# A change to a kernel

A Trainium2 kernel in Tile. Each change is traced through the code before it is run; then its result is given, and at the end why.

## The inputs

From the reference program:

~~~python
D_MODEL = 2048
BATCH = 1
SEQ = 256
DEPTH = 1
GRID_W = 64
GM_GROUPS = 8
GM_HEAD = 128
GM_WIDTH = GM_GROUPS * GM_HEAD
CHUNK = 128
NA_HEADS = 16
NA_HEAD_DIM = 64
NA_WIDTH = NA_HEADS * NA_HEAD_DIM
NA_KR = 8
NA_KC = 16
N_BRANCH = 2
IN_COLS = 2 * GM_WIDTH + 3 * NA_WIDTH + N_BRANCH * D_MODEL
D_FF = 5504
CONV_W = 3
RMS_EPS = 1e-6
LN_EPS = 1e-5
NEG_INF = -1e30
kernel_name = "hybrid_gmlp_natten_convffn_encoder"
_drawn_inputs = setup_inputs
def setup_inputs(seed: int = 0) -> dict:
    key = jax.random.key(seed)
    ks = jax.random.split(key, 17)
    f32 = jnp.float32
    n = lambda k, s: jax.random.normal(k, s, f32)
    return {
        "x": n(ks[0], (BATCH, SEQ, D_MODEL)),
        "norm_mix": 1.0 + 0.1 * n(ks[1], (DEPTH, D_MODEL)),
        "w_in": n(ks[2], (DEPTH, D_MODEL, IN_COLS)) * D_MODEL ** -0.5,
        "gm_ln_g": 1.0 + 0.1 * n(ks[3], (DEPTH, GM_WIDTH)),
        "gm_ln_b": 0.01 * n(ks[4], (DEPTH, GM_WIDTH)),
        "gm_w_s": n(ks[5], (DEPTH, GM_GROUPS, CHUNK, CHUNK)) * CHUNK ** -0.5,
        "gm_b_s": 1.0 + 0.1 * n(ks[6], (DEPTH, GM_GROUPS, CHUNK)),
        "na_rpb": 0.5 * n(ks[7], (DEPTH, NA_HEADS, 2 * NA_KR - 1, 2 * NA_KC - 1)),
        "w_branch": n(ks[8], (DEPTH, GM_WIDTH + NA_WIDTH, D_MODEL)) * GM_WIDTH ** -0.5,
        "w_out": n(ks[9], (DEPTH, D_MODEL, D_MODEL)) * D_MODEL ** -0.5,
        "norm_ffn": 1.0 + 0.1 * n(ks[10], (DEPTH, D_MODEL)),
        "w_up": n(ks[11], (DEPTH, D_MODEL, 2 * D_FF)) * D_MODEL ** -0.5,
        "conv_k": n(ks[12], (DEPTH, CONV_W, 2 * D_FF)) * CONV_W ** -0.5,
        "conv_b": 0.01 * n(ks[13], (DEPTH, 2 * D_FF)),
        "w_down": n(ks[14], (DEPTH, D_FF, D_MODEL)) * D_FF ** -0.5,
        "norm_final": 1.0 + 0.1 * n(ks[15], (D_MODEL,)),
    }
def setup_inputs(seed=0):
    import zlib
    import numpy as np
    out = dict(_drawn_inputs(seed))
    spreads = {}
    factors = {'gm_ln_b': 8.0, 'conv_b': 8.0}
    for name, (base, spread) in spreads.items():
        noise = np.random.default_rng([zlib.crc32(name.encode()), seed]).standard_normal(out[name].shape)
        drawn = base * np.exp(spread * noise) if base else spread * noise
        out[name] = __import__('jax').numpy.asarray(drawn.astype(out[name].dtype))
    for name, factor in factors.items():
        out[name] = (out[name] * factor).astype(out[name].dtype)
    return out
~~~

## The kernel

This version passes the check below. Parts that the changes do not touch are left out, as marked.

~~~python
from contextlib import ExitStack
import concourse.bass as bass
import concourse.tile as tile
from concourse import mybir
from concourse._compat import with_exitstack
from concourse.masks import make_identity
F32 = mybir.dt.float32
BF16 = mybir.dt.bfloat16
F32R = mybir.dt.float32r
AF = mybir.ActivationFunctionType
OP = mybir.AluOpType
AX = mybir.AxisListType
PSUM = bass.MemoryType.PSUM
T = 256
D = 2048
NT = T // 128
KD = D // 128
GMW = 1024
GMG = 8
HEADS = 16
NAW = 1024
DFF = 5504
NF = DFF // 128
IN_COLS = 2 * GMW + 3 * NAW + 2 * D
U0, V0, Q0, K0, VA0, GA0, GB0 = 0, 1024, 2048, 3072, 4096, 5120, 7168
RPB_R, RPB_C = 15, 31
NEG = -1e30
ROWS = T // 64
NBLK = 4
WIN = 32
WIN0 = (0, 8, 24, 32)
HPG = 4
RUN = (ROWS - 1) * RPB_C + WIN
RMS_EPS = 1e-6
LN_EPS = 1e-5
LOAD_AHEAD = 5
SPLIT_AHEAD = 3
WAKE = 9
V_QUADS, V_ORDER = ((5,), (0, 1, 6, 7, 8, 9, 10, 11, 12, 13, 2, 3, 4, 5, 14, 15))
VA_QUADS, VA_ORDER = ((2, 4, 6), (6, 7, 0, 1, 2, 3, 10, 11, 4, 5, 14, 15, 12, 13, 8, 9))
X_TURN = ((0, 0), (3, 1), (4, 2), (5, 3), (1, 4), (2, 5), (6, 6), (7, 9))
SPLIT_TO = (2, 4, 4, 7, 8, 8, 11, 12, 12)
STATS_AT, NORM_AT, LN_AT, LATE_AT, ATTN_AT = ((7, 8, 10, 11, 13, 14, 15, 16), 17, 31, 33, 2)
LOAD_ROWS, LOAD_WS, LOAD_LN, LOAD_LATE = ((8, 11, 14, 17), 30, (24, 26, 28), 20)
GELU_AT = (21, 18)
X_SUMS = ((1, 5, 6), (2, 12, 13), (6, 18, 19))
GATE_KEPT, GATE_MADE = (1, 2, 6), (0, 3, 4)
GATE_QUADS = ((0, 1, 2, 4, 5, 6),) * 2
GATE_ORDER = ((2, 3, 0, 1, 4, 5, 10, 11, 12, 13, 6, 7, 8, 9, 14, 15), (8, 9, 6, 7, 12, 13, 14, 15, 2, 3, 0, 1, 4, 5, 10, 11))
GATE_SPLIT = ({0: (2, 4, 3), 3: (1, 2, 1)}, {3: (2, 2, 2), 0: (4, 2, 1)})
GATE_TILES = (0, 1, 2, 0, 1, 2, 2, 1, 0)
# ... lines 52 to 58 stand in the diff
OUT_QUADS = ((1, 2, 3, 4, 5),) * 2
OUT_ORDER = ((10, 11, 0, 1, 6, 7, 2, 3, 8, 9, 4, 5, 12, 13, 14, 15),) * 2
OUT_SET = 3
OUT_JOB = (10, (15, 15, 15, 15), (17, 20))
OUT_SPLIT = ({3: (16, 14), 4: (5, 5)}, {3: (12, 10), 4: (12, 10)})
TURN_X2 = (13, 1)
# ... lines 65 to 77 stand in the diff
@with_exitstack
def trunk_kernel(ctx, tc, x, x_t, vecs, w_in, ln_g, ln_b, w_st, b_s, rpb, w_branch, w_out, w_up, w_down,
                 norm_final, out):
    nc = tc.nc
    ctx.enter_context(tc.manual_schedule())
    def pool(name, side="left", bufs=1, space=None):
        kw = {} if space is None else {"space": space}
        st = ExitStack()
        p = st.enter_context(tc.tile_pool(name=name, bufs=bufs, side=side, reuse_waits="tile", **kw))
        return p, st
    def keep(name, side="left", bufs=1, space=None):
        p, st = pool(name, side, bufs, space)
        ctx.push(st)
        return p
    psum = keep("psum", bufs=8, space=PSUM)
    const = keep("const")
    wpool = keep("weights")
    tmp = keep("tmp")
    hpool = keep("hT")
    turns, turns_st = pool("turns")
    turns = {"p": turns}
    ypool, y_st = pool("yT", "right")
    junk = tmp.tile([128, 512], F32, name="junk")
    def bank():
        return psum.tile([128, 512], F32, name="bank")
    pieces = []
    def plan(src, row0, nk, blocks):
        first = len(pieces)
        for k in range(0, nk, 2):
            pieces.append((src, row0 + k * 128, min(2, nk - k), blocks, 128 * src.shape[-1]))
        return first
    def plan_wide(src, row0, order, c0):
        first = len(pieces)
        for k in order:
            pieces.append((src, row0 + k * 128, 2, (c0, 512, 1, 0), 512))
        return first
    raw, split_t = {}, {}
    whole, units, halved = {}, {}, set()
    n_loaded = [0]
    n_split = [0]
    def load_to(n):
        while n_loaded[0] < min(n, len(pieces)):
            i = n_loaded[0]
            n_loaded[0] += 1
            if i in preload:
                for f in preload[i]:
                    f()
            src, r0, kn, (c0, cn, nb, cs), step = pieces[i]
            if i in halved:
                kn = 1
            w = wpool.tile([128, 2, 512], F32, name="wraw", bufs=LOAD_AHEAD)
            ld = src.shape[-1]
            if i == 0:
                for k in range(kn):
                    nc.sync.dma_start(w[:, k, :cn], src[r0:r0 + 128, c0 + k * step:c0 + k * step + cn])
            elif nb == 1:
                nc.sync.dma_start(
                    w[:, :kn, :cn],
                    bass.AP(tensor=src.tensor, offset=src.offset + r0 * ld + c0,
                            ap=[[ld, 128], [step, kn], [1, cn]]))
            else:
                for b in range(nb):
                    nc.sync.dma_start(
                        w[:, :kn, b * cn:(b + 1) * cn],
                        bass.AP(tensor=src.tensor, offset=src.offset + r0 * ld + c0 + b * cs,
                                ap=[[ld, 128], [step, kn], [1, cn]]))
            raw[i] = w
            if i in whole:
                whole[i] = w
    def split_to(n):
        while n_split[0] < min(n, len(pieces)):
            i = n_split[0]
            n_split[0] += 1
            src, r0, kn, (c0, cn, nb, cs), step = pieces[i]
            w = raw.pop(i)
            if i == len(pieces) - 1:
                h, l = (ff["twice"].tile([128, 2, 512], F32R, name=n) for n in ("h13", "l13"))
            else:
                h = wpool.tile([128, 2, 512], F32R, name="whi", bufs=SPLIT_AHEAD + 1)
                l = wpool.tile([128, 2, 512], F32R, name="wlo", bufs=SPLIT_AHEAD + 1)
# ... lines 158 to 175 left out
    def at(i, f):
        tasks.setdefault(i, []).append(f)
# ... lines 178 to 230 left out
    def run_group(g, by_block=0):
# ... lines 232 to 235 left out
        for i in range(n0, n1 - by_block):
            begin(i)
            h, l = split_t.pop(i)
            if ps is None:
# ... lines 240 to 280 left out
    def sum_acts_at(i, j, box, pair, room, name, early=False):
# ... lines 282 to 316 left out
    def weight_sums(i, box, room, halves=False):
# ... lines 318 to 340 left out
    def run_wide(g, tail=0):
# ... lines 342 to 357 left out
        for i in range(n0, n1 - tail):
            begin(i)
            q, r = divmod(i - n0, 2)
            if C is None and q in quads:
                c = [bank() for _ in range(8)]
                P, C = [c[0], c[3], c[5], c[4]], [c[1:3], c[6:]]
            elif C is None:
# ... lines 365 to 373 left out
            if r == 0:
                if P is None:
# ... lines 376 to 461 left out
    def split_pair(p, dsts, gs):
        for kk in range(2):
            nc.scalar.activation(dsts[kk][:, 0, :], p[:, kk * T:(kk + 1) * T], AF.Copy,
                                 scale=1.0 if gs is None else gs[:, kk:kk + 1])
        for kk in range(2):
            hi, lo, v = dsts[kk][:, 0, :].bitcast(F32), dsts[kk][:, 1, :], p[:, kk * T:(kk + 1) * T]
            if gs is None:
# ... lines 469 to 496 left out
    def open_y():
# ... lines 498 to 505 left out
        at(Y_LATE, rest)
# ... lines 507 to 536 left out
    def ln_stats():
# ... lines 538 to 544 left out
        box = {}
        def squares(t):
            for c in range(2):
                nc.scalar.activation(junk, gm_pool["v"][t][:, c * 512:(c + 1) * 512], AF.Square,
                                     bias=nm[:, t:t + 1], accum_out=s4[:, t, c:c + 1])
# ... lines 550 to 553 left out
        def normal(t):
            v = gm_pool["v"][t]
            nc.scalar.activation(v, v, AF.Identity, scale=box["r"][:, t:t + 1], bias=nr[:, t:t + 1])
# ... lines 557 to 606 left out
    at_pool = {}
    def ev_va_sums(P, i):
        def go():
            va = at_pool["va"] = [first_room(n, F32) for n in ("t13", "t24")]
            at_pool["va4"] = [[v[:, c] for c in range(2)] for v in va]
            post_sums(P, at_pool["va4"], junk)
        at(i + 1, go)
    def ev_va(ps, i):
        add_sums(ps, at_pool["va4"])
        va = at_pool["va"]
# ... lines 617 to 619 left out
        def windows(r):
            for b in range(NBLK):
                c0 = (r % 2) * 64 + WIN0[b]
                nc.gpsimd.dma_start(at_pool["v"][r * WIN:(r + 1) * WIN, b, :],
# ... lines 624 to 632 left out
    def ev_qk(j):
        def done(ps, i):
# ... lines 635 to 638 left out
            def spread():
                rb = st1["rb"]
                q = at_pool["p"].tile([128, 2, T], F32, name="qp")
# ... lines 642 to 645 left out
                at_pool["qk", j] = (q, a)
# ... lines 647 to 649 left out
    def bias_start(i, g):
        A = at_pool["p"]
        runs = []
        def load(b, r):
# ... lines 654 to 661 left out
        def keep_window(b):
            t, half = divmod(b, 2)
            own = slice(half * 64, (half + 1) * 64)
            bias = at_pool["bias", g][own, t]
# ... lines 666 to 670 left out
            def select(dst, src, n, side):
                sign, base, k0, k1 = side
                nc.gpsimd.affine_select(out=dst[:, :, k0:k1], in_=src[:, :, k0:k1] if src is dst else src,
                                        pattern=[[0, n], [4 * sign, k1 - k0]], compare_op=OP.is_ge, fill=NEG,
                                        base=base + 4 * sign * k0, channel_multiplier=sign)
            for h in range(HPG):
                run = runs[t][own, h]
                select(bias[:, 2 * (h % 2) + h // 2].rearrange("p (i k) -> p i k", k=WIN),
                       bass.AP(tensor=run.tensor, offset=run.offset, ap=[run.ap[0], [RPB_C, ROWS], [1, WIN]]),
                       ROWS, sides[0])
            m = bias.rearrange("p h (i k) -> p (h i) k", k=WIN)
            select(m, m, HPG * ROWS, sides[1])
        def mask(t):
            if t == 0:
                at_pool["bias", g] = A.tile([128, NT, HPG, 128], F32, name="bias")
            for b in (2 * t, 2 * t + 1):
                keep_window(b)
        for n in range(NBLK * ROWS):
            at(i + n // 4, lambda n=n: load(*divmod(n, ROWS)))
        for t in range(NT):
            at(i + 6 + t, lambda t=t: mask(t))
    def attend(j, i):
        A = at_pool["p"]
        box = {}
        last = HEADS // 4 - 1
        def scores():
            q, a = at_pool.pop(("qk", j))
# ... lines 698 to 708 left out
            sc = A.tile([128, 2, NT, 256], F32, name="sc")
            bias = at_pool["bias", j].rearrange("p t (s m) n -> p s t (m n)", s=2)
            for s in range(2):
                nc.vector.scalar_tensor_tensor(sc[:, s], pp[s].rearrange("p (t n) -> p t n", t=NT), 0.125,
                                               bias[:, s], op0=OP.mult, op1=OP.add)
            mx = const.tile([128, 8], F32, name="mx", bufs=2)
            sm = const.tile([128, 8], F32, name="sm", bufs=2)
            w = sc.rearrange("p s t (m n) -> p (s t m) n", m=2)
# ... lines 717 to 720 left out
        def soft(ns):
            w, mx, sm = box["p"], box["mx"], box["sm"]
            for n in ns:
                nc.scalar.activation(w[:, n], w[:, n], AF.Exp, bias=mx[:, n:n + 1], accum_out=sm[:, n:n + 1])
# ... lines 725 to 738 left out
        def apply():
            pT = box["pT"]
            pp = bank()
            for m in range(2):
                for b in range(NBLK):
                    for s in range(2):
                        h, q = 4 * j + 2 * m + s, (b % 2) * 64
                        nc.tensor.matmul(pp[s * 64:(s + 1) * 64, m * T + b * 64:m * T + (b + 1) * 64],
                                         at_pool["v"][:, b, h * 64:(h + 1) * 64],
                                         pT[:, 4 * s + 2 * (b // 2) + m, q:q + 64],
                                         start=True, stop=True, skip_group_check=True)
            at_pool["done"] = at_pool.get("done", 0) + 2
# ... lines 751 to 754 left out
        def point():
            if j > 1:
                at_pool["apply", j - 2]()
            if j:
                at_pool["turn", j - 1]()
            scores()
        def behind():
            at_pool["apply", j - 1]()
            turn()
        at_pool["turn", j], at_pool["apply", j] = turn, apply
# ... lines 765 to 801 left out
    def ev_branch(br, j):
        def done(ps, i):
# ... lines 804 to 806 left out
            if br == 1:
# ... lines 808 to 813 left out
                at(i + 1 if j == 3 else g_m2[0][1] + TURN_LATE if j == 1 else i + 2, lambda: turn_m(j))
# ... lines 815 to 905 left out
    def ev_up(f0, nb):
        def done(ps, i):
# ... lines 908 to 916 left out
            def conv(b):
                c = []
                for u, ch in ((a[b], f0 + b), (a[n + b], NF + f0 + b)):
                    nc.vector.tensor_mul(u, u, rs["rb"])
                    v = ff["p"].tile([128, T], F32, name="tc", bufs=4)
                    nc.scalar.activation(v, u, AF.Identity, scale=ck[:, 1, ch:ch + 1], bias=ck[:, 3, ch:ch + 1])
# ... lines 923 to 929 left out
            def gate(b, g, v):
# ... lines 931 to 934 left out
                if b and (f0 // 2 in ff["kept"] or f0 // 2 in DOWN_LATE):
# ... lines 936 to 940 left out
            def sums_split():
                w = own["w"]
                if f0 // 2 in DOWN_LATE:
# ... lines 944 to 964 left out
    def square_columns(t, j, v=None):
        nc.scalar.activation(junk, columns_of(t, j) if v is None else v, AF.Square, accum_out=fin["ss"][:, t, j:j + 1])
# ... lines 967 to 969 left out
    def ev_down(ps, i):
# ... lines 971 to 976 left out
        def columns(j):
            for t in range(NT):
                at(i + SCALE_AT[2 * j + t], lambda t=t: scale_columns(t, j))
            at(i + SCALE_AT[2 * j + 1] + 3, fin["load"])
# ... lines 981 to 987 left out
    def finish(ps, t, c):
# ... lines 989 to 1012 left out
        nc.scalar.activation(q, ss, AF.Sqrt, scale=1.0 / D, bias=pt)
# ... lines 1014 to 1020 left out
        def scale(c0, c1, u=None):
            w = v[:, c0:c1]
            nc.vector.tensor_scalar(w, w if u is None else u, both, None, op0=OP.mult)
# ... lines 1024 to 1043 left out
    w_br, w_o, w_u, w_d = w_branch[0], w_out[0], w_up[0], w_down[0]
# ... lines 1045 to 1073 left out
    g_kept, x_kept = {}, {}
# ... lines 1075 to 1084 left out
    def kept_sums(pair, box):
        held = [s for p, s in gate_held.values() if p == pair]
# ... lines 1087 to 1091 left out
        o = sums_room(f"s{n}", F32R)
        nc.sync.dma_start(o.bitcast(F32), x_kept[pair])
        box["s"] = sums_of(o)
        gate_held[n] = pair, box["s"]
    g_gw = [wide(w_in2, 0, GATE_ORDER[br], (GA0, GB0)[br] + 1024, xt, GATE_QUADS[br], sums_room,
                 (ev_gate_sums(br), ev_gate_wide(br)), stored=kept_sums, lead=(2, 4)[br], behind=((), (0,))[br],
                 split=(GATE_SPLIT[br], split_read(g_kept, br, lambda pair, name: sums_room("k" + name, F32R), nc.sync)))
            for br in range(2)]
    g_m2 = [g_branch(br, j) for j in (2, 3) for br in range(2)]
    out_room = {n: f"h{m}" for m, n in enumerate(("s0", "s1", "s2", "s3", "h13", "l13", "h24", "l24"))}
    def out_sums_room(name, dt):
        if name in ("s0", "s1", "s2", "s3"):
            return hpool.tile([128, 2, 512], dt, name=out_room[name])
        return sums_room("l24" if name == "f" else name, dt)
    def split_ahead(src, kept, room, high, queue, pair, g, c0, load_at, adds, splits, later, raw=None, last=False):
        box = {}
        def load():
            w = box["w"] = (at_pool[raw] if raw else room()).tile([128, 4, 512], F32, name="tw")
            ld = src.shape[-1]
            queue.dma_start(w, bass.AP(tensor=src.tensor, offset=src.offset + pair * 256 * ld + c0,
                                           ap=[[ld, 128], [128 * ld, 2], [1, 1024]]))
        def add(d, a, b):
            w = box["w"]
            nc.vector.tensor_add(w[:, d], w[:, a], w[:, b])
        def split(c):
            w = box["w"][:, c:c + 2]
            h = box[c] = room().tile([128, 2, 512], F32R, name=high(c))
            nc.scalar.activation(h, w, AF.Copy)
            nc.vector.tensor_sub(w.bitcast(F32R), w, h.bitcast(F32))
        def write(c, n):
            for dst, v in zip(kept[pair, g][n], (box[c].bitcast(F32), box["w"][:, c:c + 2])):
                queue.dma_start(dst, v)
        at(load_at, load)
        for i, (d, a, b) in zip(adds, ((0, 0, 1), (1, 1, 3), (3, 0, 3), (2, 2, 3))):
            if last:
                at(i - 1, lambda i=i, d=d, a=a, b=b: at(i, lambda: add(d, a, b)))
            else:
                at(i, lambda d=d, a=a, b=b: add(d, a, b))
        for i, c, name in zip(splits, (0, 2), ("13", "24")):
            at(i, lambda c=c: split(c))
            at(i + later, lambda c=c, name=name: write(c, name))
    def split_rows(name, pair, g):
        return {m: [dram.tile([128, 2, 512], F32, name=f"{name}_{h}{m}_{pair}_{g}") for h in "hl"]
                for m in ("13", "24")}
    def out_split_tile(pair, name):
        if pair == OUT_SET:
            return hpool.tile([128, 2, 512], F32R, name=out_room[name])
        return rs["twice"].tile([128, 2, 512], F32R, name=name)
    t_kept = {}
    g_o = [wide(w_o, 0, OUT_ORDER[g], g * 1024, lambda k: mg["mT"][k], OUT_QUADS[g], sums_room,
                (ev_sums(2 * g, sums_room), ev_out(g)), m_sums, split=(OUT_SPLIT[g], split_read(t_kept, g, out_split_tile)), late=g == 0) for g in range(2)]
    dram = keep("dram", space=bass.MemoryType.DRAM)
    for n, (pair, g) in enumerate((pair, g) for g in range(2) for pair in OUT_SPLIT[g]):
        t_kept[pair, g] = split_rows("out", pair, g)
        i = g_at[2 * n][1]
        split_ahead(w_o, t_kept, lambda: at_pool["jobs"], lambda c: f"th{c}", nc.sync, pair, g, g * 1024, i + OUT_JOB[0], [i + a for a in OUT_JOB[1]],
                    [i + a for a in OUT_JOB[2]], 4, last=True)
    for n, (pair, br) in enumerate((pair, br) for br in range(2) for pair in GATE_SPLIT[br]):
        g_kept[pair, br] = split_rows("gate", pair, br)
        i, (a, b, c) = (g_at[2 * n][1], GATE_JOB) if n else (0, GATE_FIRST)
        split_ahead(w_in2, g_kept, lambda: at_pool["jobs"],
                    lambda c: f"th{c}", nc.sync, pair, br, (GA0, GB0)[br] + 1024, i + a, [i + k for k in b],
                    [i + k for k in c], 3, "jobs2" if n else "jobs")
    def keep_sums(q):
        nc.gpsimd.dma_start(x_kept[q], first_sums[2 * q]["tile"].bitcast(F32))
    for n, q in enumerate(GATE_KEPT):
        at(KEEP_AT[n], lambda q=q: keep_sums(q))
    for q in GATE_KEPT + GATE_MADE:
        x_kept[q] = dram.tile([128, 2, 512], F32, name=f"xsums{q}")
    def sums_job(q, i, j, tiles):
        box = {}
        def sums():
            w, box["o"] = tiles()
            box["w"], a = w, x_pairs[q]
            f = w[:, 0].rearrange("p (k t) -> p k t", k=2)
            nc.vector.tensor_add(f, a[:, :, 0, :].bitcast(F32), a[:, :, 1, :].bitcast(F32))
            act_blocks(w[:, 1], *(f[:, k, t * 128:(t + 1) * 128] for k in range(2) for t in range(2)))
        def split():
            w, o = box["w"], box["o"]
            nc.scalar.activation(o[:, 0], w[:, 1], AF.Copy)
# ... lines 1172 to 1178 stand in the diff
        t = at_pool["jobs2"].tile([128, 4, 512], F32, name="tw")
        return t[:, :2], t[:, 2:].bitcast(F32R)
    for q, i, j, w, o in GATE_SUMS:
        sums_job(q, i, j, lambda w=w, o=o: in_y((w, o)))
    sums_job(GATE_MADE[-1], g_at[8][1] + GATE_LATE, g_at[8][1] + GATE_LATE + 1, in_jobs)
    for n, q in enumerate(OUT_PAIRS):
        i = g_m2[0][1] + OUT_SUMS[n]
        at(i, lambda n=n, q=q: turned_sums(q, m_sums[2 * q]))
        at(i + 1, lambda n=n, q=q: act_sums_split(m_sums[2 * q], out_sums_room, f"s{n}"))
    g_up = []
    for f in range(0, NF, 2):
        nb = min(2, NF - f)
        g_up.append(stationary(w_u, 0, KD, f * 128, nb * 128, 2, DFF, lambda k: rs["h", k], ev_up(f, nb)))
    h_room = {n: f"h{i}" for i, n in enumerate(("t13", "t24", "h13", "h24", "l13", "l24", "s0", "s1"))}
    def down_room(name, dt):
        return hpool.tile([128, 2, 512], dt, name=h_room[name])
    def freed(pair):
        return ff["ap"][pair].rearrange("p a b t -> p a (b t)")
    def stored(pair, box):
        if pair in DOWN_LATE:
            o = freed(DOWN_LATE[pair][0])
            nc.gpsimd.dma_start(o.bitcast(F32), ff["late"][pair])
            box["s"] = sums_of(o)
            return
        first = "turn" not in ff
        n = ff["turn"] = -1 if first else (ff["turn"] + 1) % 3
        if first:
            o = three(down_room("l24", F32R))
        elif n == 2:
            o = ff["third"].tile([128, 2, 384], F32R, name="s2")
        else:
            o = three(down_room(f"s{n}", F32R))
        nc.gpsimd.dma_start(o.bitcast(F32), ff["kept"][pair])
        box["s"] = [(o[:, 0, n * 128:(n + 1) * 128], o[:, 1, n * 128:(n + 1) * 128]) for n in range(3)]
        box["s"].append((fourth(pair, 0), fourth(pair, 1)))
    def down_split_tile(pair, name):
        if pair in DOWN_LATE:
            return freed(DOWN_LATE[pair][1 + ("h13", "l13", "h24", "l24").index(name)])
        return ff["twice"].tile([128, 2, 512], F32R, name=name)
    d_kept = {}
    def down_order(g):
        kept = list(DOWN_ORDER if g else DOWN_PAIRS)
        free = [p for p in range(NF // 2) if p not in kept]
        pairs = [(kept if q in DOWN_QUADS[g] else free).pop(0) for q in range(NF // 2)]
        return tuple(2 * p + kk for p in pairs for kk in range(2)) + (NF - 1,)
    g_dn = [wide(w_d, 0, down_order(g), g * 1024, lambda k: ff["a"][k], DOWN_QUADS[g], down_room,
                 (ev_sums(2 * g, down_room), ev_down if g == 0 else finish), stored=stored,
                 ahead={p: n[0] for p, n in DOWN_LEADS[g].items()},
                 split=({p: DOWN_LEADS[g].get(p, (6, 6)) for p in (*DOWN_SPLIT, *(DOWN_LATE if g else ()))}, split_read(d_kept, g, down_split_tile))) for g in range(2)]
    ff["late"] = {p: dram.tile([128, 2, 512], F32, name=f"sums{p}") for p in DOWN_LATE}
    ff["kept"] = {p: dram.tile([128, 2, 384], F32, name=f"sums{p}") for p in DOWN_PAIRS}
    for p, turn in zip(DOWN_SPLIT, DOWN_JOBS):
        for g in range(2):
            d_kept[p, g] = split_rows("down", p, g)
            i = g_up[turn[g]][1]
            split_ahead(w_d, d_kept, lambda: ff["more"], lambda c: "so", nc.gpsimd, p, g, g * 1024, i, range(i + 6, i + 10), (i + 10, i + 12), 0)
# ... lines 1235 to 1241 stand in the diff
    preload[3] = [lambda: load_xt(2 * first_chunk + 1, 1)]
    for n, (c, _) in enumerate(X_TURN[2:]):
        preload.setdefault(n + 4, []).append(lambda c=c: load_xt(2 * c, 2))
    for n, i in enumerate(LOAD_ROWS):
        preload.setdefault(i, []).append(lambda n=n: load_x(512 * n, 512))
    at(0, lambda: x_split(0))
    at(0, lambda: split_to(1))
    at(1, lambda: x_split(2 * first_chunk))
    at(1, lambda: split_to(3))
    at(1, lambda: x_split(2 * first_chunk + 1))
    for c, i in X_TURN[2:]:
        at(i, lambda c=c: x_chunk(c))
    def x_stats(c, t):
        nc.scalar.activation(junk, xs[:, t, c * 512:(c + 1) * 512], AF.Square, accum_out=xsq[:, t, c:c + 1])
    for n, i in enumerate(STATS_AT):
        at(i, lambda n=n: x_stats(*divmod(n, 2)))
    at(NORM_AT, x_norm)
    at(LATE_AT, lambda: st1.__setitem__("rb", bcast_cols(st1["r"])))
    G, G_st = pool("gmlp", "right")
    gm_pool["p"] = G
    gm_pool["wsT"] = G.tile([128, GMG, 128], F32, name="wsT")
    gm_pool["g"] = G.tile([128, GMW], F32, name="lng")
    gm_pool["b"] = G.tile([128, GMW], F32, name="lnb")
    gm_pool["bs"] = G.tile([128, GMG, 128], F32, name="bsb")
    preload[LOAD_WS] = [load_ws]
    for n, (dst, src) in enumerate(((gm_pool["g"], ln_g), (gm_pool["b"], ln_b),
                                    (gm_pool["bs"].rearrange("p a b -> p (a b)"), b_s))):
        preload[LOAD_LN[n]] = [lambda dst=dst, src=src: nc.sync.dma_start(
            dst, bass.AP(tensor=src.tensor, offset=src.offset, ap=[[0, 128], [1, GMW]]))]
    preload.setdefault(LOAD_LATE, []).append(load_late)
    def open_attn():
        xin_st.close()
        A, at_pool["st"] = pool("attn")
        at_pool["p"] = A
        at_pool["v"] = A.tile([128, NBLK, NAW], F32, name="vw")
        bias_start(g_u[1][1] + 2, 0)
        at_pool["jobs"], at_pool["jobs_st"] = pool("jobs")
    at(g_u[0][1] + ATTN_AT, open_attn)
    run_wide(g_v)
    run_wide(g_va)
    for g in g_u:
        run_group(g)
    run_group(g_at[0])
    G_st.close()
    at_pool["jobs2"], jobs2_st = pool("jobs2")
    mg["p"], mg_st = pool("merge", "right")
    mg["fp"], f_st = pool("turned", "right")
    for g in g_at[1:]:
        run_group(g)
    run_group(g_m[0])
    assert at_pool["done"] == HEADS // 2
    jobs2_st.close()
    at_pool["jobs_st"].close()
    at_pool["st"].close()
    turns_st.close()
    open_m(0)
    s_room["p"], s_st = pool("sums")
    for g in g_m[1:]:
        run_group(g)
    for g in g_gw:
        run_wide(g)
    s_st.close()
    open_m(1)
    s_room["p"], s_room["st"] = pool("sums")
    for g in g_m2:
        run_group(g)
    rs["ss"] = const.tile([128, NT, 4], F32, name="ss_2")
    def open_x2():
        f_st.close()
        mg_st.close()
        y_st.close()
        xp, xp_st = pool("x2", "right")
        ctx.push(xp_st)
        rs["x2"] = xp.tile([128, NT, D], F32, name="x2")
        rs["twice"], rs["twice_st"] = pool("twice")
        for j in range(4):
            at(g_o[0][1] + (2 if j < 2 else 9), lambda j=j: load_residual(j))
    at(g_o[0][1] + 2, open_x2)
    for g in g_o:
        run_wide(g)
# ... lines 1322 to 1358 left out
    fin["load"] = load_fin
# ... lines 1360 to 1395 left out
~~~

## The check

Each version is built for the chip and then run in the instruction-level simulator with its race detector on. The run must end, and the outputs must be finite and agree with the reference within bounds. A version can fail by a data race, a semaphore race, a deadlock, NaN or inf, wrong values, a read of memory that it has not written, or a refusal by the build. The simulator fills memory that was never written with NaN and refuses most reads of bytes that still belong to an earlier tile. Tile gives a tile its slot at its first write; tiles of one tag take their slots in the order in which the code first writes them, while other ready work may be reordered; a deadlock over slots is found when the kernel is built. The race detector takes semaphore waits and drains, with what follows from them, as order. Queue order serves between TensorE's matmuls and transposes, except in the row-tile case below; on another engine it does not order a compute instruction's write after an earlier compute instruction's read, whatever the distance. It also counts as data races, when nothing orders them, two engines on one PSUM bank and 32-partition quadrant, reads included; two matmuls from different row tiles of one tiling mode into one bank and quadrant; and two Pool instructions in which different Q7 cores both read or both write the same 16 partitions, the cores being counted from each operand's start partition. A wait on an engine's compute instruction covers its earlier compute instructions. Most reads of SBUF or PSUM bytes last written under another tensor's name are refused, padding included.

## Change 1, to the kernel above

~~~diff
--- before.py
+++ after.py
@@ -52,7 +52,7 @@
 GATE_FIRST = (40, (44, 46, 48, 48), (49, 51))
 GATE_JOB = (3, (6, 6, 7, 7), (9, 12))
 GATE_SUMS = ((0, 38, 40, "y4", "y5"), (3, 39, 40, "y6", "y7"))
-GATE_LATE, Y_LATE, TURN_LATE = 7, 44, 2
+GATE_LATE, Y_LATE, TURN_LATE = 9, 44, 2
 KEEP_AT = (22, 25, 29)
 OUT_PAIRS = (0, 1, 2, 3, 4)
 OUT_SUMS = (1, 3, 6, 9, 13)
@@ -65,13 +65,13 @@
 Y_GAP = 224
 PAD = 16
 DOWN_PAIRS = (2, 3, 5, 6, 7, 9, 10, 11, 13, 14, 15, 16, 17, 18)
-DOWN_QUADS = ((1, 3, 5, 6, 7, 9, 10, 11, 13, 14, 15, 17, 18, 19), (1, 2, 4, 5, 6, 8, 9, 10, 12, 13, 14, 15, 16, 17, 18))
-DOWN_ORDER = (2, 3, 5, 6, 7, 9, 10, 11, 13, 14, 15, 12, 16, 17, 18)
-DOWN_LATE = {12: (0, 2, 3, 1, 5)}
-LATE_JOBS = ((12, 0, (8, 10, 10, 11, 11, 12, 13), 0),)
+DOWN_QUADS = ((1, 3, 5, 6, 7, 9, 10, 11, 13, 14, 15, 17, 18, 19), (1, 2, 4, 5, 6, 8, 9, 10, 11, 12, 13, 14, 15, 16, 17, 18))
+DOWN_ORDER = (2, 3, 5, 6, 7, 9, 10, 11, 8, 13, 14, 15, 12, 16, 17, 18)
+DOWN_LATE = {8: (0, 2, 3, 1, 5), 12: (6, 7, 4, 9, 10)}
+LATE_JOBS = ((12, 0, (8, 10, 10, 11, 11, 12, 13), 0), (8, 8, (0, 2, 2, 3, 3, 4, 6), 0))
 DOWN_SPLIT = (2, 6, 10, 14, 17)
 DOWN_JOBS = ((0, 2), (4, 6), (8, 10), (12, 14), (16, 18))
-DOWN_LEADS = ({2: (4, 16, 16), 3: (5,), 5: (8,), 6: (7, 8, 8)}, {12: (6, 14, 10)})
+DOWN_LEADS = ({2: (4, 16, 16), 3: (5,), 5: (8,), 6: (7, 8, 8)}, {8: (6, 14, 6), 12: (6, 14, 6)})
 TWICE_AT = -15
 SCALE_AT = (14, 15, 22, 23)
 FIN_AT = 36
@@ -1172,7 +1172,7 @@
             nc.vector.tensor_sub(o[:, 1], w[:, 1], o[:, 0].bitcast(F32))
         at(i, sums)
         at(j, split)
-        at(j + 2, lambda: nc.gpsimd.dma_start(x_kept[q], box["o"].bitcast(F32)))
+        at(j + (1 if tiles is in_jobs else 2), lambda: nc.gpsimd.dma_start(x_kept[q], box["o"].bitcast(F32)))
     def in_y(names):
         return [ypool.tile([128, 2, 512], dt, name=n) for n, dt in zip(names, (F32, F32R))]
     def in_jobs():
@@ -1235,7 +1235,7 @@
     for p, group, (load, *rest), later in LATE_JOBS:
         d_kept[p, 1] = split_rows("down", p, 1)
         i = g_at[group][1]
-        split_ahead(w_d, d_kept, lambda: at_pool["jobs"], lambda c: f"th{c}", nc.gpsimd, p, 1, 1024, i + load,
+        split_ahead(w_d, d_kept, lambda: at_pool["p" if group else "jobs"], lambda c: ("bias", "sc")[c // 2] if group else f"th{c}", nc.gpsimd, p, 1, 1024, i + load,
                     [i + k for k in rest[:4]], [i + k for k in rest[4:]], later, raw="jobs2")
     first_chunk = X_TURN[1][0]
     preload[2] = [lambda: load_xt(2 * first_chunk, 1)]
~~~

### Trace

**Step 1. The hunks.**
- `GATE_LATE` 7 to 9: moves the last `sums_job` (its `tw` in pool `jobs2`) to `g_at[8][1]` + 9 and + 10.
- `DOWN_QUADS[1]`, `DOWN_ORDER`: pair 8 becomes a stored quad pair of down group 1.
- `DOWN_LATE`: pair 8 takes freed tiles 0, 2, 3, 1, 5; pair 12 takes 6, 7, 4, 9, 10.
- `LATE_JOBS`: adds job (8, 8, ...), which loads and adds W pair 8 during `g_at[8]`.
- `DOWN_LEADS[1]`: (6, 14, 6) for pairs 8 and 12.
- `sums_job`: the store moves to j + 1 when `tiles is in_jobs`.
- The late loop: `room` and `high` become lambdas choosing pool `p` (attention) with tags `bias`/`sc`, or pool `jobs` with `th0`/`th2`, by `group`.

**Step 2. Down order for g = 1.** `DOWN_ORDER` has 16 entries and so has `DOWN_QUADS[1]`. The free pairs are 0, 1, 4, 19, 20, for quads 0, 3, 7, 19, 20. The order is q0:0, q1:2, q2:3, q3:1, q4:5, q5:6, q6:7, q7:4, q8:9, q9:10, q10:11, q11:8, q12:13, q13:14, q14:15, q15:12. Each pair comes once, and the counts agree.

**Step 3. Are the freed tiles free?** Pair 8 starts at piece 22. A lead of 14 pieces gives piece 8, the start of q4; tiles 2 and 3 were used in q1 and q2. A lead of 6 gives piece 16 for tiles 1 and 5, used in q3 and q4. Pair 12 starts at piece 30. Lead 14 gives piece 16, the start of q8, for tiles 7 (q6) and 4 (q7). Lead 6 gives piece 24, q12, for 9 and 10 (q8, q9). The uses precede the reloads. How `split_read` spends the leads is left out.

**Step 4. `sums_job`.** `tiles is in_jobs` is evaluated when `sums_job` is called, and all calls stand after `def in_jobs`. `GATE_SUMS` passes lambdas, so those keep 2. The last job has sums at +9, split at +10, store at +11. `split` is issued before the store, and Tile tracks that dependence.

**Step 5. `jobs2` raw tile.** Job 8 in `g_at[8]` loads at +0, adds at +2, +2, +3, +3, and splits and writes at +4 and +6. `in_jobs` takes the same `tw` tag at +9. All accesses of the older tile are issued first, so the slot turns over in order.

**Step 6. What is `g[1]`?** Pool `jobs2` opens only after `run_group(g_at[0])`, while the job for p = 12 already asked for it at `g_at[0][1] + 8`. The printed numbers fit `g[1]` as the first piece, with 8 pieces (KD/2) per group: piece +8 is the first of `g_at[1]`.

**Step 7. Which value does `group` have when the lambdas run?** The call passes `lambda: at_pool["p" if group else "jobs"]` and `lambda c: ("bias", "sc")[c // 2] if group else f"th{c}"`. Neither binds `group` as a default. `split` calls `room().tile(..., name=high(c))`, and `split` is only registered with `at(i, lambda c=c: split(c))`; it runs later, inside `run_group`. By then the loop over `LATE_JOBS` has finished and `group` is 8. So the first job (p = 12, group 0) also picks pool `p` and the tags `bias` and `sc`. Its `i`, `load` and `rest` are evaluated at the call and stay right. The branch for `jobs` is never taken.

**Step 8. Is the wrong room harmless by size?** `bias` is [128, 2, 4, 128] F32, 4096 bytes per partition. `sc` is [128, 2, 2, 256], 4096 bytes. `h` is [128, 2, 512] F32R, 4096 bytes. It fits, so no refusal over size. The slots are the issue: pool `attn` has `bufs=1`, and neither tag overrides that.

**Step 9. Occupants at that time.** Job p = 12 first writes tag `bias` at `g_at[0]` + 12 and tag `sc` at + 13. `bias_start(g_u[1][1] + 2, 0)` makes the first bias tile in `mask(0)` at `g_u[1]` + 8, around the beginning of `g_at[0]`. It is live until `scores` of j = 0 reads it. The exact piece of that `scores` is left out, so both cases are taken.
- `scores(0)` issued after the split at + 12: bias 0 still has a reader to come when `h` is first written in its only slot.
- `scores(0)` issued before it: `sc` of j = 0 then occupies the single `sc` slot. `box["p"]` holds it, `soft` rewrites it on ScalarE, and `turn(0)` appears to consume it (its body is left out). `point()` of j = 1 runs `at_pool["turn", j - 1]()`, after a later QK group; qk jobs appear spaced 16 pieces apart. That lies well behind + 13.

In either case a tile is asked for while the slot's owner still has accesses later in the code.

**Step 10. Does the wait close a cycle?** The first write of `h` is `nc.scalar.activation(h, w, AF.Copy)`, on ScalarE. It needs the release of the old tile, which follows `scores(0)` or `turn(0)` of later code. The kernel enters `tc.manual_schedule()`, so ScalarE issues its instructions in the written order and later ScalarE work stands behind this activation. In the second case that includes the splits of later weights, on which the matmuls before `turn(0)` rest, and any remaining `soft` of the same `sc` tile. Under the manual schedule TensorE also issues in the written order, so the transposes cannot overtake the matmuls. In the first case `scores(0)` needs Q and K products prepared by work that is partly left out, but under a manual schedule its `scalar_tensor_tensor`, which reads bias 0 on VectorE, also stands behind the `tensor_sub` of `split`, which reads `h`. The activation waits for a release that waits for the activation.

**Step 11. Job 8 itself.** At `g_at[8]` + 4 and + 6 its `bias` and `sc` tiles come after the four attention groups' `scores`. Whether `turn(3)` precedes + 6 stands in left-out lines. Pool `attn` closes after `g_m[0]`, so it is still open.

**Step 12. Weighing.** The down order, the leads, the moved store and the `jobs2` tag hold. The late-bound `group` sends the old job into two single-slot attention tags in the middle of attention 0, and whichever place `scores(0)` has, one of the tags is occupied. The forecast is a slot cycle found when the kernel is built. The remaining doubt is the hidden placement of `turn(0)` and of `scores(0)`.

Verdict before the run: it deadlocks (chance of passing: 12 in 100).

### Result

The version deadlocked.

~~~text
DeadlockException: Deadlock detected!
Tile sc_2045 (needed by I-2046, InstActivation from kernel.py::1119) is waiting for a slot of tag 'sc' (without tag= or offset=, a tile's tag is its name) of pool 'attn' (bufs=1); all of that tag's slots are held by sc_1987.
Tile wraw_2186 (needed by I-2187, InstDMACopy from kernel.py::140) is waiting for a slot of tag 'wraw' (without tag= or offset=, a tile's tag is its name) of pool 'weights' (bufs=5); all of that tag's slots are held by wraw_2038, wraw_2071, wraw_2095, wraw_2129, wraw_2152.
If the tiles on a line above must be live at the same time, raise bufs= for their tag or give some of them another tag.
  line 1391, in kernel: with _tile.TileContext(nc) as tc:
~~~

## Trying a fix

Step 7 found this fault, and step 9's second case is the one that shows: `sc_2045`, needed by the activation at line 1119 in `split`, waits for `sc_1987` in pool `attn` (bufs=1). The lambdas need each iteration's own `group`; the `wraw` line is likely the jam behind it.

~~~diff
--- before.py
+++ after.py
@@ -1236,5 +1236,5 @@
         d_kept[p, 1] = split_rows("down", p, 1)
         i = g_at[group][1]
-        split_ahead(w_d, d_kept, lambda: at_pool["p" if group else "jobs"], lambda c: ("bias", "sc")[c // 2] if group else f"th{c}", nc.gpsimd, p, 1, 1024, i + load,
+        split_ahead(w_d, d_kept, lambda group=group: at_pool["p" if group else "jobs"], lambda c, group=group: ("bias", "sc")[c // 2] if group else f"th{c}", nc.gpsimd, p, 1, 1024, i + load,
                     [i + k for k in rest[:4]], [i + k for k in rest[4:]], later, raw="jobs2")
     first_chunk = X_TURN[1][0]
~~~

With `group` bound at the definition, the job for pair 12 takes `th0` and `th2` of pool `jobs` again, as in the passing version, and only the job for pair 8 uses `bias` and `sc`. No tile or byte is added to that intent. The risk left is the job at `g_at[8]` + 4 and + 6: `sc` of the last attention group must have had its last use issued by then, which rests on left-out lines. The freed-tile leads are also untested. Chance of passing: 84 in 100.

The patched version passed the check.

The pass confirms that binding `group` per job removes the slot wait; the patched version was not run on a chip. The patch cures the fault for the check and gives up no part of the change: the job for pair 12 returns to `th0` and `th2`, and pair 8 keeps `bias` and `sc`. Both lambdas of the call are mended. No run tested the other hunks alone. The try's reading of the `wraw` line as a jam rests on left-out lines.

## Why change 1 failed

The rule is Python's closure rule, taken from the code: a lambda reads a loop variable when it is called, not when it is made. With it goes the one-slot wait from the message: a tag with one slot gives nothing to a new tile while its owner still has uses later in the code. Before change 1 the two lambdas read no variable of the `LATE_JOBS` loop, which protected them.

On a chip. The build stops while the instructions are being ordered, so no program exists and nothing reaches a chip.

The trace in hindsight. The forecast of a deadlock was right, and by the true cause. Step 7 decided it. The result settles the doubt of step 9: `sc` is the blocked tag, so `scores(0)` came before the split at + 13, and the `bias` case did not occur. The message shows the slot wait of step 10; the path by which it closes into a cycle still rests on left-out lines for `turn(0)` and for the work behind it. The patched version uses `bias` and `sc` for pair 8 and passes, so these tiles get their slots; where `turn(3)` stands, the open point of step 11, is in left-out lines.

To carry over. When a table-driven loop registers work to run later, check that every lambda passed on binds the loop variables it reads, above all when a second row is added and the variable now picks a pool or a one-slot tag.
